# A change to a kernel

A Trainium2 kernel in Tile. Each change is traced through the code before it is run; then its result is given, and at the end why.

## The inputs

From the reference program:

~~~python
D_MODEL = 1024
BATCH = 1
SEQ = 512
DEPTH = 2
HEAD_DIM = 64
N_MIXERS = 4
GROUP_WIDTH = D_MODEL // N_MIXERS
RMS_EPS = 1e-6
ROPE_THETA = 500000.0
ROPE_DIM = HEAD_DIM // 4
NSA_HEADS = GROUP_WIDTH // HEAD_DIM
NSA_KV_DIM = HEAD_DIM
CMP_BLOCK = 32
CMP_STRIDE = 16
SEL_BLOCK = 64
SEL_TOP_N = 16
WINDOW = 512
SEL_Q_BLOCK = 64
WIN_Q_BLOCK = 128
FORCE_SCORE = 1e4
NSA_PROJ = GROUP_WIDTH + 6 * NSA_KV_DIM + 3 * NSA_HEADS
POOL_WINDOWS = (2, 4, 8, 16)
POOL_GROUP = GROUP_WIDTH // len(POOL_WINDOWS)
RWKV_HEADS = GROUP_WIDTH // HEAD_DIM
DECAY_LORA = 64
AAA_LORA = 64
MV_LORA = 32
GATE_LORA = 160
RWKV_GN_EPS = 64e-5
RWKV_PROJ = 3 * GROUP_WIDTH + DECAY_LORA + AAA_LORA + GATE_LORA
DIL_HEADS = GROUP_WIDTH // HEAD_DIM
DIL_PATTERNS = ((128, 1), (512, 4), (2048, 16))
DIL_Q_BLOCK = 128
DIL_PROJ = 3 * GROUP_WIDTH
IN_WIDTH = NSA_PROJ + GROUP_WIDTH + RWKV_PROJ + DIL_PROJ
N_EXPERTS = 16
N_EXPERT_GROUPS = 4
EXPERTS_PER_GROUP = N_EXPERTS // N_EXPERT_GROUPS
~~~

The reference program's inputs, by name, type and shape:

~~~text
x: float32 [1, 512, 1024]
c: float32 [1, 1024]
positions: int32 [1, 512]
ada_w: float32 [2, 1024, 6144]
ada_b: float32 [2, 6144]
norm_mix_g: float32 [2, 1024]
norm_ffn_g: float32 [2, 1024]
w_in: float32 [2, 1024, 2732]
w_out: float32 [2, 1024, 1024]
nsa_q_norm: float32 [2, 64]
nsa_k_norm: float32 [2, 3, 64]
nsa_cmp_pe: float32 [2, 2, 32, 64]
nsa_cmp_w1: float32 [2, 2, 2048, 64]
nsa_cmp_w2: float32 [2, 2, 64, 64]
pool_w: float32 [2, 4, 64, 64]
pool_scale: float32 [2, 256]
rwkv_mu: float32 [2, 1056]
rwkv_w0: float32 [2, 256]
rwkv_w2: float32 [2, 64, 256]
rwkv_a0: float32 [2, 256]
rwkv_a2: float32 [2, 64, 256]
rwkv_g2: float32 [2, 160, 256]
rwkv_k_k: float32 [2, 256]
rwkv_k_a: float32 [2, 256]
rwkv_r_k: float32 [2, 4, 64]
rwkv_ln_w: float32 [2, 256]
rwkv_ln_b: float32 [2, 256]
rwkv_v0: float32 [1, 256]
rwkv_v1: float32 [1, 256, 32]
rwkv_v2: float32 [1, 32, 256]
dil_q_norm: float32 [2, 64]
dil_k_norm: float32 [2, 64]
router_w: float32 [1024, 16]
router_b: float32 [16]
moe_w_gate: float32 [2, 16, 1024, 256]
moe_w_up: float32 [2, 16, 1024, 256]
moe_w_down: float32 [2, 16, 256, 1024]
~~~

## The kernel

This version passes the check below. Parts that the changes do not touch are left out, as marked.

~~~python
import math
from contextlib import ExitStack
from types import SimpleNamespace
import numpy as np
import concourse.bass as bass
import concourse.tile as tile
from concourse import mybir
from concourse._compat import with_exitstack
F32 = mybir.dt.float32
F32R = mybir.dt.float32r
BF = mybir.dt.bfloat16
I32 = mybir.dt.int32
U32 = mybir.dt.uint32
AF = mybir.ActivationFunctionType
OP = mybir.AluOpType
AX = mybir.AxisListType
PSUM = bass.MemoryType.PSUM
DRAM = bass.MemoryType.DRAM
L, D, S = 2, 1024, 512
# ... lines 20 to 31 stand in the diff
K_D, V_D = Q_D + 256, Q_D + 512
def _r(a, n):
    return list(range(a, a + n))
CHUNKS = {
    "c0": _r(Z_R, 256) + _r(Z_K, 256),
    "c1": _r(Z_V, 256) + _r(Z_W, 128) + _r(Z_G, 128),
    "c2": _r(UP, 256) + _r(KC, 128),
    "t0": _r(Q_A, 256) + _r(KS, 64) + _r(KW, 64) + _r(VS, 64) + _r(VW, 64),
    "t1": _r(Q_D, 256) + _r(K_D, 256),
    "t2": _r(V_D, 256) + _r(GL, 12) + _r(Z_G + 128, 32),
}
def _const_tables():
    p = np.arange(128)[:, None]
    t = {}
    t["ident"] = (p == np.arange(128)[None]).astype(np.float32)
    key = np.arange(512)[None]
# ... lines 48 to 98 left out
_PO = {}
# ... lines 100 to 104 left out
def pack(inp):
# ... lines 106 to 134 left out
    a["pcol"] = np.ascontiguousarray(np.concatenate([pc[k] for k, _ in PCOLS], 2))
# ... lines 136 to 155 left out
class _Clock:
    SEM = 130.0
    def __init__(self, nc):
# ... lines 159 to 161 left out
        self.dma = self.mark = 0.0
        nc.push_inst_callback(self.see)
    def alloc(self, tag, bufs, tile_):
        live = self.pools.setdefault(tag, [])
        base = 0.0
        if len(live) == bufs:
            n = min(live, key=self.last)
            base = self.last(n)
            live.remove(n)
            self.acc.pop(n, None)
        live.append(tile_.name)
        self.acc[tile_.name] = [(0, 128, 0, 1 << 30, base, True)]
    def last(self, name):
        return max((a[4] for a in self.acc.get(name, ())), default=0.0)
# ... lines 176 to 187 left out
    def cost(eng, inst):
        o = inst.outs[0]
        shape = [int(n) for _, n in o.ap]
# ... lines 191 to 208 left out
    def see(self, inst):
# ... lines 210 to 218 left out
        t = self.free.get(eng, 0.0)
        mine = t
        for regs, write in ((rd, False), (wr, True)):
            for name, p0, p1, lo, hi in regs:
                for q0, q1, l2, h2, end, w in self.acc.get(name, ()):
                    if (write or w) and q0 < p1 and p0 < q1 and l2 < hi and lo < h2:
                        if end > t:
                            t = end
        if "DMA" in str(inst.opcode):
            self.free[eng] = mine + (1000.0 if eng == "Pool" else 50.0)
            sizes = [4 * float(np.prod([int(n) for _, n in x.ap])) for x in outs + ins]
# ... lines 230 to 235 left out
        self.mark = max(self.mark, end)
        for regs, write in ((rd, False), (wr, True)):
            for name, p0, p1, lo, hi in regs:
                lst = self.acc.setdefault(name, [])
                if write:
                    lst[:] = [a for a in lst if not (p0 <= a[0] and a[1] <= p1 and lo <= a[2] and a[3] <= hi)]
                lst.append((p0, p1, lo, hi, end, write))
                if len(lst) > 60:
                    del lst[:20]
        self.log[inst.name] = (t, end) if self.log is not None else None
    log = {}
    @property
    def pe(self):
        return self.free.get("PE", 0.0)
class _Flag:
    done, ready = False, 0.0
class _Side(_Flag):
    def __init__(self, gen):
        self.gen, self.ready, self.wait = gen, 0.0, None
# ... lines 255 to 263 stand in the diff
        self.clock.mark = s.ready
        try:
            s.wait = next(s.gen)
        except StopIteration:
            s.done = True
            self.sides.remove(s)
        s.ready = self.clock.mark
    def _able(self):
        r = []
        for s in self.sides:
            if s.wait is not None and s.wait.done:
                s.ready, s.wait = max(s.ready, s.wait.ready), None
            if s.wait is None:
                r.append(s)
        return r
    SHARE = 800.0
    def _run_ready(self, until=None):
        while until is None or self.clock.pe < until:
            for s in self._able():
                if s.ready <= self.clock.pe + 100:
# ... lines 284 to 287 left out
    def _first(self):
        able = self._able()
        assert able, "streams wait for each other"
        self._step(min(able, key=lambda s: s.ready))
    def run(self, main):
        for r in main:
            self._run_ready(self.clock.pe + self.SHARE)
            while r is not None and not r.done:
                self._first()
                self._run_ready()
        while self.sides:
            self._first()
@with_exitstack
def fused(ctx: ExitStack, tc: tile.TileContext, A, out, dbg=None):
    nc = tc.nc
    V, SC, PE, GP, SY = nc.vector, nc.scalar, nc.tensor, nc.gpsimd, nc.sync
    ep = ctx.enter_context
    cst = ep(tc.tile_pool(name="cst", bufs=1))
    lay = ep(tc.tile_pool(name="lay", bufs=1))
# ... lines 307 to 316 stand in the diff
    W = _Weaver(K)
# ... lines 318 to 323 stand in the diff
    def TI(name, w=64, dt=F32):
        return tip.tile([128, w], dt, name=name, tag="ti")
    def PA(name):
        t_ = pa.tile([128, 512], F32, name=name, tag="a")
        K.alloc("a", 4, t_)
        return t_
    def PB(name):
        t_ = pb.tile([128, 512], F32, name=name, tag="b")
        K.alloc("b", 3, t_)
        return t_
    def dump(name, ap):
        if dbg and name in dbg:
            GP.dma_start(dbg[name], ap)
    def row(src, off, n, parts=128):
        return bass.AP(tensor=src.tensor, offset=src.offset + off, ap=[[0, parts], [1, n]])
    def cgroup(name, tile_=None):
        n = _CN[name]
        t_ = tile_ if tile_ is not None else G("c_" + name)
        GP.dma_start(t_[:, :n], A["const_" + name])
        def get(k):
            g, o, w = _CO[k]
            assert g == name
            return t_[:, o:o + w]
        return get
# ... lines 348 to 356 left out
    def load_x(src, q=None):
        r = []
        for t in range(NT):
            x_ = G("x")
            (q or SY).dma_start(x_, src[t * 128:(t + 1) * 128])
            r.append(x_)
        return r
    def rsqrt(x_, out_, n):
        xh, t_ = TI("rq_xh", n), TI("rq_t", n)
# ... lines 366 to 369 left out
        for _ in range(3):
            V.tensor_tensor(t_, out_, out_, op=OP.mult)
            V.tensor_tensor(t_, t_, xh, op=OP.mult)
            V.scalar_tensor_tensor(out_, t_, 1.5, out_, op0=OP.add, op1=OP.mult)
# ... lines 374 to 376 left out
    class Stream:
        def __init__(self, units, depth, ahead=1, raw=False, pool=0):
# ... lines 379 to 381 left out
            self.loaded, self.ready = {}, {}
        def load(self, upto):
            while self.nl < min(upto, self.cap):
                src, w = self.u[self.nl]
                v = G("raw")[:, :2 * w].rearrange("p (a b) -> p a b", a=2)
                SY.dma_start(v, src)
                self.loaded[self.nl] = v
                self.nl += 1
        def presplit(self, upto):
            while self.ns < min(upto, len(self.u)):
# ... lines 392 to 395 left out
                split(v, h_, l_, GP if self.pool and self.ns % self.pool == 0 else V)
                self.ready[self.ns] = (h_, l_)
                self.ns += 1
        def get(self):
            i = self.i
            self.i += 1
            self.load(i + 1)
            if self.raw:
                self.load(i + 1 + self.depth)
                return self.loaded.pop(i)
            self.presplit(i + 1 + self.ahead)
            self.load(i + 1 + self.depth)
            return self.ready.pop(i)
# ... lines 409 to 429 left out
    GP.dma_start(cc_, A["c"])
# ... lines 431 to 437 left out
    GP.memset(MT, 0.0)
    GP.dma_start(MT[0:12], A["ada_b"][0])
    MA, MF = {}, {}
    ada_s = Stream([(A["ada_w"][l, 2 * v + jj, u], 512) for l, v in
                    [(0, v) for v in (1, 0, 2, 4, 3, 5)] + [(1, v) for v in (1, 0, 2, 4, 3, 5)]
                    for jj in range(2) for u in range(4)], 3, raw=True)
    def ada_first():
        for j in (2, 3, 0, 1):
            ps = pd.tile([128, 512], F32, name="ada", tag="d")
            for u in range(4):
                raw = ada_s.get()
                for i in range(2):
                    k = 2 * u + i
                    g = 32 * (k % 4)
                    PE.matmul(ps[g:g + 32], lhsT=zc[:, k, 31 - j:63 - j], rhs=raw[:, i],
                              start=k < 4, stop=k >= 4)
                if u == 3:
                    V.tensor_tensor(MT, MT, ps, op=OP.add)
                yield
    def ada(vs):
        for l, v in vs:
            m_ = G("ma", (2, 512))
            GP.memset(m_, 0.0)
            SY.dma_start(m_[0:1], A["ada_b"][l:l + 1, 2 * v:2 * v + 2])
            MA[l, v] = m_
            MF[l, v] = _Flag()
            for jj in range(2):
                for u in range(4):
                    raw = ada_s.get()
                    yield
                    for i in range(2):
                        SC.activation(raw[:, i], raw[:, i], AF.Copy, scale=zc[:, 2 * u + i, 31:32])
                        GP.tensor_tensor(m_[:, jj], m_[:, jj], raw[:, i], op=OP.add)
                    if jj == 1 and u == 3:
                        MF[l, v].done, MF[l, v].ready = True, K.mark
                    yield
    def brow(l, v, jj):
        p_ = PB("brow")
        PE.matmul(p_, lhsT=bc(one1, [128, 128]), rhs=MA[l, v][:, jj], start=True, stop=True)
# ... lines 477 to 483 left out
    def rope_tables():
        posi = TI("posi", 8, I32)
        GP.memset(posi, 0)
        pa_ = A["pos"]
        with nc.allow_non_contiguous_dma(reason="positions"):
            GP.dma_start(posi[:, 0:4], bass.AP(tensor=pa_.tensor, offset=pa_.offset, ap=[[1, 128], [128, 4]]))
            GP.dma_start(posi[0:31, 4:5], bass.AP(tensor=pa_.tensor, offset=pa_.offset + 31,
# ... lines 491 to 519 left out
    for t in range(NT):
# ... lines 521 to 536 left out
    def rms(xt, n=NT):
# ... lines 538 to 545 left out
    def params(l):
        P_ = pars[l] = SimpleNamespace()
        pc = lay.tile([128, NPC], F32, name="pc")
        GP.dma_start(pc, A["pcol"][l])
        def col(name, i=0, n=1):
            o, _ = _PO[name]
            return pc[:, o + i:o + i + n]
        pr = lay.tile([128, 384], F32, name="pr")
        GP.dma_start(pr, row(A["prow"], l * 1408, 384))
        lw_ = G("lw")
        GP.dma_start(lw_[:, 0:256], A["w2a2"][l])
        GP.dma_start(lw_[:, 256:512], A["g2"][l, 0:128])
        GP.dma_start(lw_[0:32, 512:768], A["g2"][l, 128:160])
        GP.dma_start(lw_[:, 768:896], A["poolw"][l])
        GP.dma_start(lw_[:, 896:960], A["cw2"][l])
        if l:
            GP.dma_start(lw_[32:64, 512:768], A["v2"])
            GP.dma_start(lw_[:, 960:1024], A["v1"])
# ... lines 564 to 573 left out
    def layer(l, xt, mixs, moes, nmixs):
# ... lines 575 to 581 left out
        if l == 0:
            P_.scaled()
            rs = rms(xt)
            for t in range(NT):
# ... lines 586 to 589 left out
        hH = [G("hH", (2, 512), F32R) for _ in range(4)]
        hL = [G("hL", (2, 512), F32R) for _ in range(4)]
        hf = [G("hf", (2, 512)) for _ in range(4)] if l == 0 else None
        def transposed(k):
            tp = PB("tp")
            for t in range(NT):
                PE.transpose(tp[:, t * 128:(t + 1) * 128], xt[t][:, k * 128:(k + 1) * 128], ident)
            return tp
        if l == 0:
# ... lines 599 to 606 left out
            yield W.spawn(ada_first())
            ada_s.cap = len(ada_s.u)
            mcv = mc[:, 0:16].rearrange("p (q j) -> p q j", q=4)
            for q in range(4):
                PE.matmul(mcv[:, q], lhsT=MT[:, q * 128:(q + 1) * 128], rhs=C("sel")[:, 0:4],
                          start=True, stop=True)
            V.scalar_tensor_tensor(A1.rearrange("p (j q) -> p q j", j=2), mcv[:, :, 2:4], 1.0,
                                   col("gmix", 0, 8).rearrange("p (j q) -> p q j", j=2),
                                   op0=OP.add, op1=OP.mult)
            V.tensor_copy(B1.rearrange("p (j q) -> p q j", j=2), mcv[:, :, 0:2])
        else:
            A1, B1 = P_.A1, P_.B1
        parts = [(hH[k // 2][:, k % 2], hL[k // 2][:, k % 2]) for k in range(8)]
        late = None
        for k in range(8):
            if l == 0:
# ... lines 623 to 629 stand in the diff
                V.tensor_scalar(f_, src, A1[:, k:k + 1], B1[:, k:k + 1], op0=OP.mult, op1=OP.add)
            SC.activation(parts[k][0], f_, AF.Copy)
            if late:
                V.tensor_tensor(late[2], late[0], late[1].bitcast(F32), op=OP.subtract)
            late = (f_,) + parts[k]
        V.tensor_tensor(late[2], late[0], late[1].bitcast(F32), op=OP.subtract)
        hH = [hH[k // 2][:, k % 2] for k in range(8)]
        hL = [hL[k // 2][:, k % 2] for k in range(8)]
        yield
        def cchunk(name, evac):
            n = len(CHUNKS[name])
            ps = [PA(name) for _ in range(n // 128)]
            for u in range(4):
                wh, wl = mixs.get()
                for c in range(n // 128):
                    cs_ = slice(c * 128, (c + 1) * 128)
                    for i in range(2):
                        k = 2 * u + i
                        mm3(ps[c], wh[:, i, cs_], wl[:, i, cs_], hH[k], hL[k], k == 0, k == 7)
                    if u == 3:
                        evac(c, ps[c])
                    yield
        def tchunk(name, evac):
            n = len(CHUNKS[name])
            ps = [PA(name) for _ in range(NT)]
            for u in range(4):
                wh, wl = mixs.get()
                for t in range(NT):
                    ts_ = slice(t * 128, (t + 1) * 128)
                    for i in range(2):
                        k = 2 * u + i
                        mm3(ps[t][:, :n], hH[k][:, ts_], hL[k][:, ts_], wh[:, i], wl[:, i],
                            k == 0, k == 7)
                    if u == 3:
                        evac(t, ps[t])
# ... lines 665 to 669 left out
        if l == 0:
            W.spawn(rope_tables())
# ... lines 672 to 683 left out
        R = cgroup("rwkv")
        rw = {}
        def rwkv_v():
            if l == 0:
                GP.tensor_copy(vfirst, zv)
                return
            vr = PB("vr")
            for i in range(2):
                PE.matmul(vr[32:64], lhsT=v1t[:, i], rhs=zv[:, i], start=i == 0, stop=i == 1)
            vrs = G("vrs", (2, 512))
            SC.activation(vrs[32:64, 0], vr[32:64], AF.Copy)
            for i in range(2):
                yield
                vq = PB("vq")
                PE.matmul(vq, lhsT=v2t[:, i * 128:(i + 1) * 128], rhs=vrs[32:64, 0], start=True, stop=True)
# ... lines 699 to 705 stand in the diff
        def rwkv_kk():
            sq = G("sq", (2, 512))
            for i in range(2):
                SC.activation(sq[:, i], zk[:, i], AF.Square, scale=col("kk", i))
            yield
            ss = PB("ss")
            ssv = ss[:, 0:16].rearrange("p (t h) -> p t h", t=4)
            for i in range(2):
                for t in range(NT):
                    PE.matmul(ssv[:, t, 2 * i:2 * i + 2], lhsT=sq[:, i, t * 128:(t + 1) * 128],
                              rhs=R("bones")[:, 0:128:64], start=True, stop=True)
            ssb, rkk = TI("ssb", 16), TI("rkk", 16)
            V.tensor_scalar(ssb, ss[:, 0:16], 1e-24, None, op0=OP.max)
            rsqrt(ssb, rkk, 16)
            rw["rkk"] = rkk
        def c64(ap):
            return ap.rearrange("p (c i) -> p c i", c=8)
        AR = [G("ar", (8, 2, 64)) for _ in range(2)]
        BK = [G("bk", (8, 2, 64)) for _ in range(2)]
        bv = G("bv", (2, 512))
        pcs = [lay.tile([128, 8], F32, name=f"pcs{i}") for i in range(2)]
        def rwkv_prep(i, kk_side, v_side):
# ... lines 728 to 747 left out
            for t in range(NT):
# ... lines 749 to 766 left out
            rw["bonus", i] = W.spawn(bonus(i, lw, k_, v_side))
# ... lines 768 to 774 left out
        LM = [G("lm", (8, 2, 64)) for _ in range(2)]
        RR = [G("rr", (8, 2, 64)) for _ in range(2)]
        Y, XX, TZ = G("Y", (2, 8, 64)), G("X", (2, 8, 64)), G("tz", (2, 8, 64))
        def inverse(par):
# ... lines 779 to 814 left out
            for lv in range(1, 6):
# ... lines 816 to 820 left out
                GP.memset(tsb, 0.0)
# ... lines 822 to 840 left out
                y_ = blocks(Y[:, par], 1)
                V.tensor_tensor(y_, y_, yps[:, 0:256].rearrange("p (a n b) -> p a n b", a=8, b=b), op=OP.add)
# ... lines 843 to 846 left out
        def tokens():
# ... lines 848 to 871 left out
            for f_ in lm_done:
                yield f_
# ... lines 874 to 884 left out
        def rwkv(kk_side, v_side):
            SC.activation(zwa[0:64], zwa[0:64], AF.Tanh)
            yield
            for s_ in [W.spawn(rwkv_prep(i, kk_side, v_side), front=True) for i in range(2)]:
                yield s_
            inv = [W.spawn(inverse(par), front=True) for par in range(2)]
            yield v_side
            tok = W.spawn(tokens())
# ... lines 893 to 897 left out
            def chunk_out(c):
# ... lines 899 to 905 left out
                if c:
                    o1 = [PB("o1") for _ in range(2)]
# ... lines 908 to 916 left out
            for c in range(8):
# ... lines 918 to 922 left out
                if c:
                    us = [PB("us") for _ in range(2)]
# ... lines 925 to 935 left out
                    for i in range(2):
                        GP.tensor_scalar(sd[:, i * 64:(i + 1) * 64], st[c][:, i * 64:(i + 1) * 64],
# ... lines 938 to 962 left out
                outs_.append(W.spawn(chunk_out(c)))
# ... lines 964 to 967 left out
            sq = G("sq", (2, 512))
            o4 = osb.rearrange("p t (h n) -> p (t h) n", n=64)
            for q in range(2):
# ... lines 971 to 974 left out
                SC.activation(sq[:, q], osb[:, 2 * q:2 * q + 2].rearrange("p a b -> p (a b)"), AF.Square)
                V.tensor_reduce(vs_[:, q * 8:(q + 1) * 8], sq[:, q].rearrange("p (g n) -> p g n", g=8),
# ... lines 977 to 984 left out
            for i in range(2):
                yield rw["bonus", i]
                tp = PB("otp")
                for t in range(NT):
                    PE.transpose(tp[:, t * 128:(t + 1) * 128], osb[:, t, i * 128:(i + 1) * 128], ident)
                y_ = sq[:, i]
                V.tensor_scalar(y_, tp, col("lnw", i), col("lnb", i), op0=OP.mult, op1=OP.add)
                V.tensor_tensor(y_, y_, bv[:, i], op=OP.add)
                V.tensor_tensor(y_, y_, gate[:, i], op=OP.mult)
            yield hdone
            mix_tiles(4)
            for i in range(2):
                split(sq[:, i], mixH[4 + i], mixL[4 + i])
        gate = G("gate", (2, 512))
        def rwkv_gate():
            for z_, n_ in ((zg, 128), (zgt_t, 32)):
                SC.activation(z_[:n_], z_[:n_], AF.Tanh, scale=0.5)
                V.tensor_scalar(z_[:n_], z_[:n_], 0.5, 0.5, op0=OP.mult, op1=OP.add)
# ... lines 1003 to 1010 left out
        def pool(pu):
            y_ = G("py", (2, 512))
            for i in range(2):
                u = pu[:, i]
                s2 = G("ps", (2, 512))
                s_, n_ = s2[:, 0], s2[:, 1]
# ... lines 1017 to 1019 left out
                if i:
                    for lag in (2, 4):
                        V.tensor_tensor(n_[:, lag:], s_[:, lag:], s_[:, 0:512 - lag], op=OP.add)
                        V.tensor_copy(n_[:, 0:lag], s_[:, 0:lag])
                        s_, n_ = n_, s_
                    lag = 8
                V.tensor_copy(n_[0:64], s_[0:64])
                V.tensor_tensor(n_[64:128, lag:], s_[64:128, lag:], s_[64:128, 0:512 - lag], op=OP.add)
                V.tensor_copy(n_[64:128, 0:lag], s_[64:128, 0:lag])
                m_ = s_
                V.scalar_tensor_tensor(m_, n_, C("invw")[:, i:i + 1], u, op0=OP.mult, op1=OP.subtract)
                fx = TI("fx", 16)
                V.tensor_tensor(fx, n_[:, 0:16], C("invc")[:, i * 16:(i + 1) * 16], op=OP.mult)
                V.tensor_tensor(m_[:, 0:16], fx, u[:, 0:16], op=OP.subtract)
                yield
                pp_ = PB("pp")
                for g in range(2):
                    gs_ = slice(64 * g, 64 * g + 64)
                    PE.matmul(pp_[gs_], lhsT=poolw[gs_, i], rhs=m_[gs_], start=True, stop=True)
                V.tensor_scalar(y_[:, i], pp_, col("psc", i), None, op0=OP.mult)
                yield
            yield hdone
            mix_tiles(2)
            for i in range(2):
                split(y_[:, i], mixH[2 + i], mixL[2 + i])
# ... lines 1045 to 1051 stand in the diff
                                sq[:, :ng * 64].rearrange("p (g c) -> p g c", g=ng), axis=AX.X, op=OP.add)
            V.tensor_scalar(msq, msq, 1.0 / 64, EPS, op0=OP.mult, op1=OP.add)
            rr = TI("rr", 4 * ng)
# ... lines 1055 to 1061 stand in the diff
                V.tensor_tensor(n3[:, 0:4], r3[:, 0:4], bc(rt[:, 0:4, None], [128, 4, 64]), op=OP.mult)
                if ng == 6:
                    for j in range(2):
                        V.scalar_tensor_tensor(n3[:, 4 + 2 * j:6 + 2 * j], bc(r3[:, 4 + j:5 + j], [128, 2, 64]),
                                               rt[:, 4 + j:5 + j], bc(pr[:, None, 64 + 64 * j:128 + 64 * j], [128, 2, 64]),
                                               op0=OP.mult, op1=OP.mult)
                    V.tensor_tensor(n3[:, 0:4], n3[:, 0:4], bc(pr[:, None, 0:64], [128, 4, 64]), op=OP.mult)
                else:
                    V.tensor_tensor(n3[:, 4:8], r3[:, 4:8], bc(rt[:, 4:8, None], [128, 4, 64]), op=OP.mult)
                    V.tensor_tensor(n3[:, 0:4], n3[:, 0:4], bc(pr[:, None, 192:256], [128, 4, 64]), op=OP.mult)
                    V.tensor_tensor(n3[:, 4:8], n3[:, 4:8], bc(pr[:, None, 256:320], [128, 4, 64]), op=OP.mult)
                rope(n3, 8, t)
                yield
                tp = PB("qt")
                for j in range(4):
                    PE.transpose(tp[:, j * 128:(j + 1) * 128], n_[:, j * 128:(j + 1) * 128], ident)
# ... lines 1078 to 1080 left out
                dst.append(q_[:, t % 2])
                yield
        def compress(kv):
            cps = PB("cps")
            for u in range(2):
                w1 = G("w1", (16, 64))
                SY.dma_start(w1, A["cw1"][l][:, u * 16:(u + 1) * 16])
                for t_ in range(16):
                    tk = u * 16 + t_
                    for j in range(2):
                        js = slice(64 * j, 64 * j + 64)
                        PE.matmul(cps[js, 0:33], lhsT=w1[js, t_], rhs=kv[js, tk:tk + 513:16], start=tk == 0,
# ... lines 1093 to 1132 left out
        v_side = W.spawn(rwkv_v())
        kk_side = W.spawn(rwkv_kk(), front=True)
        gate_side = _Flag()
        rk_side = W.spawn(rwkv(kk_side, v_side), front=True)
        pu, kv = G("pu", (2, 512)), G("kv")
        GP.dma_start(kv[:, 512:544], A["pe"][l])
        yield from cchunk("c2", lambda c, p: SC.activation((pu[:, 0], pu[:, 1], kv[:, 0:512])[c], p, AF.Copy))
        pool_side = W.spawn(pool(pu))
        cmp_side = W.spawn(compress(kv))
        vdt = [G("vdt") for _ in range(2)]
        vd = [vdt[t // 2][:, (t % 2) * 300:(t % 2) * 300 + 300] for t in range(NT)]
        vsw = [vdt[t // 2][:, 600 + (t % 2) * 128:728 + (t % 2) * 128] for t in range(NT)]
# ... lines 1145 to 1149 left out
        def post_t2():
            xp = PB("xgt")
            for t in range(NT):
# ... lines 1153 to 1159 left out
        W.spawn(post_t2(), front=True)
        W.spawn(ada([(l, v) for v in (2, 4, 3, 5)] + ([] if last else [(l + 1, 1), (l + 1, 0)])))
        QA, QD = [], []
        rawA = [G("rawA", (2, 512)) for _ in range(2)]
# ... lines 1164 to 1167 left out
        qa_side = W.spawn(qkprep(rawA, 6, QA))
        rawD = [G("rawD", (2, 512)) for _ in range(2)]
        yield from tchunk("t1", lambda t, p: SC.activation(rawD[t // 2][:, t % 2], p, AF.Copy))
        hdone.done = True
        qd_side = W.spawn(qkprep(rawD, 8, QD))
# ... lines 1173 to 1177 left out
        OA = {}
        def cmp_soft(i):
            sm = SM("scm")
            sm4 = sm.rearrange("p (r i c) -> p r i c", r=2, i=2)
            for par in range(2):
                pp = slice(64 * par, 64 * par + 64)
                s_ = PB("scp")
                for hp in range(2):
                    PE.matmul(s_[:, hp * 32:(hp + 1) * 32], lhsT=QA[i][pp, hp], rhs=kct[pp], start=True, stop=True)
# ... lines 1187 to 1193 left out
            if i == 0:
                V.tensor_tensor(sm3, sm3, bc(C("c01")[:, None, :], [128, 4, 32]), op=OP.mult)
            V.tensor_reduce(dn_, sm3, axis=AX.X, op=OP.add)
            V.tensor_scalar(dn_, dn_, 1e-30, None, op0=OP.max)
            V.reciprocal(dn_, dn_)
            V.tensor_tensor(dn_.rearrange("p (r i) -> p r i", r=2),
                            gates[:, i].rearrange("p (i r b) -> p r i b", i=2, r=2)[:, :, :, 0],
                            dn_.rearrange("p (r i) -> p r i", r=2), op=OP.mult)
            V.tensor_tensor(sm3, sm3, bc(dn_[:, :, None], [128, 4, 32]), op=OP.mult)
            return sm
        def cmp_out(i, sm):
            ctp = PB("ctp")
            PE.transpose(ctp[:, 0:128], sm, ident)
            cpt = SM("cpt")
            V.tensor_copy(cpt, ctp[:, 0:128])
# ... lines 1209 to 1215 stand in the diff
            n = (i + 1) * 128
            Q = QA if kind == 0 else QD
            kj = 2 + br if kind == 0 else 2 + hp
            mask = AC("causal" if kind == 0 else "logc")
            ss_ = [PA("s") for _ in range(2)]
            P = G("P", (2, 512))
            mx, den = TI("mx", 2), TI("den", 2)
            for kb in range(i + 1):
                for par in range(2):
                    pp = slice(64 * par, 64 * par + 64)
                    PE.matmul(ss_[par][:, kb * 128:(kb + 1) * 128], lhsT=Q[i][pp, hp], rhs=Q[kb][pp, kj],
                              start=True, stop=True)
            for par in range(2):
                V.tensor_tensor_reduce(P[:, par, :n], ss_[par][:, :n], mask[:, 512 - n:], 1.0, 3e38, op0=OP.add,
                                       op1=OP.min, accum_out=mx[:, par:par + 1])
# ... lines 1231 to 1234 left out
        def tpose(i, kind, hp, br, P, den):
# ... lines 1236 to 1248 left out
            if kind == 0:
                V.tensor_tensor(w_, gates[:, i, hp * 6 + 1 + br:hp * 6 + 5 + br:3], w_, op=OP.mult)
            return pt, w_
        def pv(i, kind, hp, br, pt, w_):
            o = PB("o")
            for par in range(2):
                for kb in range(i + 1):
                    vals = vsw[kb][:, 64 * br:64 * br + 64] if kind == 0 else \
                        vd[kb][:, (2 * hp + par) * 64:(2 * hp + par + 1) * 64]
                    PE.matmul(o[:, par * 64:(par + 1) * 64], lhsT=pt[:, par, kb * 128:(kb + 1) * 128], rhs=vals,
                              start=kb == 0, stop=kb == i)
            for par in range(2):
                dst = OA[i][:, kind * 256 + (2 * hp + par) * 64:kind * 256 + (2 * hp + par + 1) * 64]
# ... lines 1262 to 1266 left out
        def mixout(i):
            tp = PB("mtp")
            oa = OA.pop(i)
            for j in range(4):
                PE.transpose(tp[:, j * 128:(j + 1) * 128], oa[:, j * 128:(j + 1) * 128], ident)
# ... lines 1272 to 1278 left out
        def router_prep():
# ... lines 1280 to 1283 left out
            SY.dma_start(rwt, A["rw"])
            rbt = cm_[:, 256:272]
            SY.dma_start(rbt, row(A["rb"], 0, NE))
            RP.A2 = G("A2", (2, 512))
            SY.dma_start(RP.A2, row(A["prow"], l * 1408 + 384, 1024))
# ... lines 1289 to 1297 left out
            for jj in range(2):
                SC.activation(RP.g1s[:, jj], brow(l, 2, jj), AF.Copy)
# ... lines 1300 to 1318 left out
            for jj in range(2):
                yield
                V.scalar_tensor_tensor(RP.A2[:, jj], brow(l, 4, jj), 1.0, RP.A2[:, jj], op0=OP.add, op1=OP.mult)
                SC.activation(RP.B2[:, jj], brow(l, 3, jj), AF.Copy)
# ... lines 1323 to 1336 left out
        def finish(i, ps):
            for p in ps:
# ... lines 1339 to 1342 left out
        for j in range(0, len(pairs), 6):
            i = pairs[j][0]
            cmp = W.spawn(cmp_branch(i))
            for p in pairs[j:j + 6]:
                run_.append(W.spawn(pair(p, cmp)))
                yield
                if len(run_) >= 4:
                    yield run_[-4]
            fins.append(W.spawn(finish(i, run_[-6:])))
        prep_side = W.spawn(router_prep())
        for p in fins:
            yield p
        yield rk_side
        yield pool_side
        yield prep_side
        xt = RP.x
        MC = RP.MC
        h2d = dr.tile([S, D], F32, name=f"h2d{l}")
        yd = dr.tile([2 * S, D], F32, name=f"yd{l}")
        rsl = lay.tile([128, 4], F32, name="rsl")
        lgt = lay.tile([128, 64], F32, name="lgt")
# ... lines 1364 to 1378 stand in the diff
                          stop=k == 3)
            ls_ = lgt[:, t * 16:(t + 1) * 16]
            if q:
                V.tensor_tensor(ls_, ls_, lg[:, 0:16], op=OP.add)
            else:
                V.tensor_copy(ls_, lg[:, 0:16])
        def norm(g, after):
            ts = slice(2 * g, 2 * g + 2)
            ms = TI("ms", 2)
            V.tensor_tensor(ms, ms2[:, ts, 0], ms2[:, ts, 1], op=OP.add)
# ... lines 1389 to 1394 stand in the diff
            for t in (2 * g, 2 * g + 1):
                for j, eng in ((0, V), (1, GP)):
# ... lines 1397 to 1406 stand in the diff
        def route(g, normed):
            ts, cs = slice(2 * g, 2 * g + 2), slice(32 * g, 32 * g + 32)
            lg3 = lgt[:, cs].rearrange("p (t e) -> p t e", t=2)
            V.tensor_tensor(lg3, lg3, bc(rsl[:, ts, None], [128, 2, 16]), op=OP.mult)
            V.tensor_tensor(lg3, lg3, bc(RP.rbias[:, None, :], [128, 2, 16]), op=OP.add)
            aff, sel = TI("aff", 32), TI("sel", 32)
            SC.activation(aff, lgt[:, cs], AF.Tanh, scale=0.5)
            V.scalar_tensor_tensor(sel.rearrange("p (t e) -> p t e", t=2), aff.rearrange("p (t e) -> p t e", t=2),
                                   0.5, bc(RP.rb5[:, None, :], [128, 2, 16]), op0=OP.mult, op1=OP.add)
            sg4 = sel.rearrange("p (g e) -> p g e", e=4)
            prs = SM("prs")
            p6 = prs[:, 0:48].rearrange("p (g e) -> p g e", e=6)
            V.tensor_tensor(p6[:, :, 0:3], sg4[:, :, 0:3], sg4[:, :, 1:4], op=OP.add)
            V.tensor_tensor(p6[:, :, 3:5], sg4[:, :, 0:2], sg4[:, :, 2:4], op=OP.add)
            V.tensor_tensor(p6[:, :, 5], sg4[:, :, 0], sg4[:, :, 3], op=OP.add)
# ... lines 1422 to 1444 left out
                for u in range(t):
                    PE.matmul(rps[:, rs_], lhsT=oneb, rhs=mb[:, u * 16:(u + 1) * 16], start=False, stop=u == t - 1)
            V.scalar_tensor_tensor(dt_[:, ts, :, 1], o4[:, 1], float(S), dt_[:, ts, :, 3], op0=OP.mult, op1=OP.add)
            V.tensor_scalar(aff, aff, 0.5, 0.5, op0=OP.mult, op1=OP.add)
            V.tensor_tensor(aff, aff, mb[:, cs], op=OP.mult)
            V.scalar_tensor_tensor(rank[:, cs], rps[:, 0:32], 1.0, mb[:, cs], op0=OP.add, op1=OP.mult)
            gsum = TI("gsum", 2)
            V.tensor_reduce(gsum, aff.rearrange("p (t e) -> p t e", t=2), axis=AX.X, op=OP.add)
            V.reciprocal(gsum, gsum)
            V.tensor_tensor(dt_[:, ts, :, 2], aff.rearrange("p (t e) -> p t e", t=2),
                            bc(gsum[:, :, None], [128, 2, 16]), op=OP.mult)
            if g == 0:
                yield
                for e in range(4):
                    onehot(e, (0, 1), V)
# ... lines 1460 to 1470 stand in the diff
                    k = 2 * u + i
                    mm3(ps, mixH[k][:, ts_], mixL[k][:, ts_], wh[:, i], wl[:, i], k == 0, k == 7)
            if jj == 0:
                ps = [PA("wo") for _ in range(NT)]
                for u in range(4):
                    mixs.ahead = u + 1
                    w_ = mixs.get()
                    for t in range(NT):
                        part(ps[t], t, *w_, u)
                        if u == 3:
                            evac(t, ps[t])
                        yield
# ... lines 1483 to 1503 stand in the diff
            yield s_
        info = {}
        tki = lay.tile([128, 16], I32, name="tki")
        dsi = lay.tile([128, 16], I32, name="dsi")
        wt = lay.tile([128, 16], F32, name="wt")
        def slots(e0, e1):
            sps = PB("sps")
            for e in range(e0, e1):
                for t in range(NT):
                    s_ = (e - e0) * 4
                    PE.matmul(sps[:, s_:s_ + 4], lhsT=oh[e][:, t], rhs=dt_[:, t, e], start=t == 0, stop=t == 3)
                oh.pop(e)
                info[e] = (tki[:, e:e + 1], dsi[:, e:e + 1], wt[:, e:e + 1])
            s3 = sps[:, :4 * (e1 - e0)].rearrange("p (e c) -> p e c", c=4)
            V.tensor_copy(tki[:, e0:e1], s3[:, :, 0])
# ... lines 1519 to 1521 left out
        def gather(e):
            g_ = G("ga")
            GP.indirect_dma_start(out=g_, out_offset=None, in_=h2d,
# ... lines 1525 to 1534 left out
        def more_slots():
            for e in range(4, NE, 2):
                onehot(e, range(NT), GP)
                onehot(e + 1, range(NT), GP)
                yield
                slots(e, e + 2)
                SF[e].done, SF[e].ready = True, K.mark
# ... lines 1542 to 1553 left out
        def gateup(e, u):
# ... lines 1555 to 1557 left out
            wh, wl = moes.get()
# ... lines 1559 to 1577 left out
        def down(e):
            hl = act.pop(e)
            yo = G("yo")
            for jj in range(2):
                wh, wl = moes.get()
# ... lines 1583 to 1585 left out
                V.tensor_tensor(yo[:, jj * 512:(jj + 1) * 512], dp, g2s[:, jj], op=OP.mult)
            st_ = GP.indirect_dma_start(out=yd, out_offset=bass.IndirectOffsetOnAxis(ap=info[e][1], axis=0),
# ... lines 1588 to 1590 left out
            scat.append(st_)
        cmax = lay.tile([128, 1], I32, name="cmax")
        def counts():
            cnp = PB("cnt")
            for t in range(NT):
# ... lines 1596 to 1599 left out
        def overflow():
            over = nc.values_load(cmax[0:1, 0:1], min_val=0, max_val=S)
            with tc.If(over > 128):
                ec = lay.tile([128, 16], F32, name="ec")
                GP.iota(ec, pattern=[[1, 16]], base=0, channel_multiplier=0, allow_small_or_imprecise_dtypes=True)
                with tc.For_i(0, NE, 1) as e:
                    em, re_, t_ = TI("em", 16), TI("re_", 4), TI("ot")
                    V.tensor_scalar(em, ec, 0.0, None, op0=OP.is_equal)
                    V.tensor_scalar(ec, ec, 1.0, None, op0=OP.subtract)
                    t3 = t_.rearrange("p (t e) -> p t e", t=4)
                    V.tensor_tensor(t3, rank.rearrange("p (t e) -> p t e", t=4), bc(em[:, None, :], [128, 4, 16]),
                                    op=OP.mult)
                    V.tensor_reduce(re_, t3, axis=AX.X, op=OP.add)
                    d4, de = TI("d4"), TI("de", 16)
                    for t in range(NT):
                        dm = d4.rearrange("p (e c) -> p e c", e=16)
                        V.tensor_tensor(dm, dt_[:, t], bc(em[:, :, None], [128, 16, 4]), op=OP.mult)
                        V.tensor_reduce(de[:, t * 4:(t + 1) * 4], d4.rearrange("p (e c) -> p c e", e=16),
                                        axis=AX.X, op=OP.add)
                    g_, gT, aa_, yo = G("ga"), G("oeT", (8, 128)), G("ac", (2, 512)), G("yo")
                    ac, aT = aa_[:, 0], aa_[:, 1]
                    wts_ = [G("raw", (2, 512)) for _ in range(4)]
# ... lines 1622 to 1628 stand in the diff
                            PE.matmul(sps[:, 0:4], lhsT=oh[:, t], rhs=de[:, t * 4:(t + 1) * 4], start=t == 0,
                                      stop=t == 3)
                        sl = TI("osl", 4)
                        V.tensor_copy(sl, sps[:, 0:4])
                        tki, dsi = TI("otk", 1, I32), TI("ods", 1, I32)
                        V.tensor_copy(tki, sl[:, 0:1])
                        V.tensor_scalar(dsi, sl[:, 1:2], 8192.0, None, op0=OP.add)
                        GP.indirect_dma_start(out=g_, out_offset=None, in_=h2d,
                                              in_offset=bass.IndirectOffsetOnAxis(ap=tki, axis=0))
                        for q in range(2):
                            tp = PB("etp")
                            for kk in range(4):
                                k = q * 4 + kk
                                PE.transpose(tp[:, kk * 128:(kk + 1) * 128], g_[:, k * 128:(k + 1) * 128], ident)
                            V.tensor_copy(gT[:, 4 * q:4 * q + 4].rearrange("p a b -> p (a b)"), tp)
                        p = PA("gu")
                        for u in range(4):
                            wt_ = wts_[u]
                            SY.dma_start(wt_, A["w_gu"][l, bass.ds(e, 1), u].rearrange("o p a b -> (o p) a b"))
# ... lines 1648 to 1657 left out
                        for jj in range(2):
                            wt_ = wts_[jj]
                            SY.dma_start(wt_, A["w_dn"][l, bass.ds(e, 1), jj].rearrange("o p a b -> (o p) a b"))
# ... lines 1661 to 1664 left out
                            V.tensor_tensor(yo[:, jj * 512:(jj + 1) * 512], dp, g2s[:, jj], op=OP.mult)
                        GP.indirect_dma_start(out=yd, out_offset=bass.IndirectOffsetOnAxis(ap=dsi, axis=0),
# ... lines 1667 to 1678 left out
        for jj in range(2):
            SC.activation(g2s[:, jj], brow(l, 5, jj), AF.Copy)
        W.spawn(more_slots())
        etrans(0)
        for u in range(4):
            gateup(0, u)
            moes.load(moes.i + LOADS[2])
            yield
        cols_side = None
        for e in range(NE):
# ... lines 1689 to 1696 left out
            if e == 9 and not last:
                pars[l + 1].scaled()
                cols_side = W.spawn(next_cols())
# ... lines 1700 to 1720 left out
        for t in range(NT):
            y0, y1 = G("y0"), G("y1")
            SY.dma_start(y0, yd[t * 128:(t + 1) * 128])
            SY.dma_start(y1, yd[S + t * 128:S + (t + 1) * 128])
            ys.append((y0, y1))
# ... lines 1726 to 1738 left out
        for t, (y0, y1) in enumerate(ys):
            for y_ in (y0, y1):
                (GP if t == 2 else V).tensor_tensor(xt[t], xt[t], y_, op=OP.add)
            SY.dma_start((out if last else xs_d)[t * 128:(t + 1) * 128], xt[t])
# ... lines 1743 to 1746 left out
        xt = [xn[t] for t in range(NT)] if not last else None
        nxt.append(xt)
# ... lines 1749 to 1757 left out
    W.run(program())
# ... lines 1759 to 1773 left out
~~~

## The check

Each version is built for the chip and then run in the instruction-level simulator with its race detector on. The run must end, and the outputs must be finite and agree with the reference within bounds. A version can fail by a data race, a semaphore race, a deadlock, NaN or inf, wrong values, a read of memory that it has not written, or a refusal by the build. The simulator fills memory that was never written with NaN and refuses most reads of bytes that still belong to an earlier tile. Tile gives a tile its slot at its first write; tiles of one tag take their slots in the order in which the code first writes them, while other ready work may be reordered; a deadlock over slots is found when the kernel is built.

## Change 1, to the kernel above

~~~diff
--- before.py
+++ after.py
@@ -20,12 +20,12 @@
 NT = S // 128
 NE, DE = 16, 256
 NEG = -1e30
-NG = 41
+NG, NH = 39, 8
 EPS = 1e-6
 GN_EPS = 64e-5
 EH = math.exp(-0.5)
 BIG = 1e9
-LOADS = (8, 24, 14)
+LOADS = (3, 18, 12)
 Q_A, KC, VC, KS, VS, KW, VW, GL, UP, ZR = 0, 256, 320, 384, 448, 512, 576, 640, 652, 908
 Z_R, Z_K, Z_V, Z_W, Z_A, Z_G = ZR, ZR + 256, ZR + 512, ZR + 768, ZR + 832, ZR + 896
 Q_D = ZR + 1056
@@ -255,9 +255,9 @@
 class _Weaver:
     def __init__(self, clock):
         self.clock, self.sides = clock, []
-    def spawn(self, gen, front=False):
+    def spawn(self, gen, front=False, ready=0.0):
         s = _Side(gen)
-        s.ready = self.clock.pe
+        s.ready = max(self.clock.pe, ready)
         self.sides.insert(0 if front else len(self.sides), s)
         return s
     def _step(self, s):
@@ -307,10 +307,10 @@
     smp = ep(tc.tile_pool(name="smp", bufs=11))
     tip = ep(tc.tile_pool(name="tip", bufs=26))
     gp = ep(tc.tile_pool(name="gp", bufs=NG))
+    hp = ep(tc.tile_pool(name="hp", bufs=NH))
     pa = ep(tc.tile_pool(name="pa", bufs=4, space=PSUM))
     pd = ep(tc.tile_pool(name="pd", bufs=1, space=PSUM))
     pb = ep(tc.tile_pool(name="pb", bufs=3, space=PSUM))
-    ohp = ep(tc.tile_pool(name="ohp", bufs=4))
     dr = ep(tc.tile_pool(name="dr", bufs=1, space=DRAM))
     ep(tc.manual_schedule())
     K = _Clock(nc)
@@ -318,6 +318,10 @@
     def G(name, shape=(1024,), dt=F32):
         t_ = gp.tile([128] + list(shape), dt, name=name, tag="g")
         K.alloc("g", NG, t_)
+        return t_
+    def HG(name):
+        t_ = hp.tile([128, 512], F32, name=name, tag="h")
+        K.alloc("h", NH, t_)
         return t_
     def SM(name, w=128, dt=F32):
         return smp.tile([128, w], dt, name=name, tag="sm")
@@ -623,7 +627,7 @@
                 src = f_ = hf[k // 2][:, k % 2]
             else:
                 src = transposed(k)
-                f_ = G("hf1")[:, 0:512]
+                f_ = HG("hf1")
             if k % 2:
                 SC.activation(f_, src, AF.Identity, scale=A1[:, k:k + 1], bias=B1[:, k:k + 1])
             else:
@@ -699,7 +703,7 @@
                 sg = vrs[:, 1]
                 SC.activation(sg, vq, AF.Tanh, scale=0.5, bias=hv[:, 4 + i:5 + i])
                 V.tensor_scalar(sg, sg, 0.5, 0.5, op0=OP.mult, op1=OP.add)
-                df = G("df")[:, 0:512]
+                df = HG("df")
                 V.tensor_tensor(df, vfirst[:, i], zv[:, i], op=OP.subtract)
                 V.tensor_tensor(df, df, sg, op=OP.mult)
                 V.tensor_tensor(zv[:, i], zv[:, i], df, op=OP.add)
@@ -1045,7 +1049,7 @@
         def qkprep(raws, ng, dst):
             msq = TI("msq", 4 * ng)
             for t in range(NT):
-                sq = G("sq")
+                sq = HG("sq")
                 raw = raws[t // 2][:, t % 2]
                 SC.activation(sq[:, :ng * 64], raw[:, :ng * 64], AF.Square)
                 V.tensor_reduce(msq[:, t * ng:(t + 1) * ng],
@@ -1055,7 +1059,7 @@
             rsqrt(msq, rr, 4 * ng)
             yield
             for t in range(NT):
-                n_ = G("qn")[:, 0:512]
+                n_ = HG("qn")
                 n3 = n_.rearrange("p (g c) -> p g c", g=8)
                 r3 = raws[t // 2][:, t % 2].rearrange("p (g c) -> p g c", g=8)
                 rt = rr[:, t * ng:(t + 1) * ng]
@@ -1209,7 +1213,7 @@
             yield
             o = PB("ocmp")
             PE.matmul(o[:, 0:256], lhsT=cpt, rhs=VB, start=True, stop=True)
-            OA[i] = G("oa")[:, 0:512]
+            OA[i] = HG("oa")
             SC.activation(OA[i][:, 0:256], o[:, 0:256], AF.Copy)
             yield
         def soft(i, kind, hp, br):
@@ -1364,15 +1368,15 @@
         ms2 = lay.tile([128, 4, 2], F32, name="ms2")
         rank = lay.tile([128, 64], F32, name="rank")
         mb = lay.tile([128, 64], BF, name="mb")
-        hs = [G("h2") for _ in range(NT)]
-        oh = {}
+        hs = {}
+        oh, hsides = {}, {}
         def half(t, q):
-            xT_ = G("xT")[:, 0:512]
+            xT_ = HG("xT")
             tp = PB("tp2")
             for k in range(4):
                 PE.transpose(tp[:, k * 128:(k + 1) * 128], xt[t][:, (4 * q + k) * 128:(4 * q + k + 1) * 128], ident)
             V.tensor_copy(xT_, tp)
-            yield
+            yield hsides.get((t, q - 1))
             lg = PB("lg")
             for k in range(4):
                 PE.matmul(lg[:, 0:16], lhsT=xT_[:, k * 128:(k + 1) * 128], rhs=RP.rwa[:, 4 * q + k], start=k == 0,
@@ -1389,6 +1393,7 @@
             V.tensor_scalar(ms, ms, 1.0 / D, EPS, op0=OP.mult, op1=OP.add)
             rsqrt(ms, rsl[:, ts], 2)
             for t in (2 * g, 2 * g + 1):
+                hs[t] = G("h2")
                 SC.activation(hs[t], xt[t], AF.Copy, scale=rsl[:, t:t + 1])
             after.done, after.ready = True, K.mark
             yield
@@ -1397,10 +1402,10 @@
                     js = slice(j * 512, (j + 1) * 512)
                     eng.tensor_tensor(hs[t][:, js], hs[t][:, js], RP.A2[:, j], op=OP.mult)
                     eng.tensor_tensor(hs[t][:, js], hs[t][:, js], RP.B2[:, j], op=OP.add)
-                SY.dma_start(h2d[t * 128:(t + 1) * 128], hs[t])
+                GP.dma_start(h2d[t * 128:(t + 1) * 128], hs[t])
         def onehot(e, ts, eng):
             if e not in oh:
-                oh[e] = ohp.tile([128, 4, 128], F32, name="oh")
+                oh[e] = HG("oh").rearrange("p (a b) -> p a b", a=4)
             for t in ts:
                 eng.tensor_scalar(oh[e][:, t], MC("iota1"), rank[:, t * 16 + e:t * 16 + e + 1], None,
                                   op0=OP.is_equal)
@@ -1460,11 +1465,12 @@
         for jj in range(2):
             js = slice(jj * 512, (jj + 1) * 512)
             def evac(t, p_):
-                y_ = G("wo")[:, 0:512]
+                y_ = HG("wo")
+                K.mark = 0.0
                 V.tensor_tensor(y_, p_, RP.g1s[:, jj], op=OP.mult)
                 V.tensor_tensor(xt[t][:, js], xt[t][:, js], y_, op=OP.add)
                 SC.activation(PB("jk"), xt[t][:, js], AF.Square, accum_out=ms2[:, t, jj:jj + 1])
-                return W.spawn(half(t, jj), front=True)
+                hsides[t, jj] = W.spawn(half(t, jj), front=True, ready=K.mark)
             def part(ps, t, wh, wl, u):
                 ts_ = slice(t * 128, (t + 1) * 128)
                 for i in range(2):
@@ -1483,21 +1489,21 @@
                 moes.load(LOADS[0])
             else:
                 us = [mixs.get() for _ in range(4)]
-                hsides, rsides = [], []
+                rsides = []
                 for t in range(NT):
                     ps = PA("wo")
                     for u in range(4):
                         part(ps, t, *us[u], u)
                         yield
-                    hsides.append(evac(t, ps))
+                    evac(t, ps)
                     if t % 2:
                         normed = _Flag()
-                        W.spawn(norm(t // 2, normed), front=True)
+                        W.spawn(norm(t // 2, normed), front=True, ready=K.mark)
                         def routed(g, normed, waits):
                             for w_ in waits:
                                 yield w_
                             yield from route(g, normed)
-                        rsides.append(W.spawn(routed(t // 2, normed, hsides[-2:] + [normed] + rsides[-1:])))
+                        rsides.append(W.spawn(routed(t // 2, normed, [hsides[t - 1, 1], hsides[t, 1], normed] + rsides[-1:])))
                 del us, w_
         moes.load(LOADS[1])
         for s_ in rsides:
@@ -1622,7 +1628,7 @@
                     for _ in range(1, NT):
                         V.tensor_scalar(re_, re_, 128.0, None, op0=OP.subtract)
                         sps = PB("sps")
-                        oh = ohp.tile([128, 4, 128], F32, name="oh")
+                        oh = HG("oh").rearrange("p (a b) -> p a b", a=4)
                         for t in range(NT):
                             V.tensor_scalar(oh[:, t], MC("iota1"), re_[:, t:t + 1], None, op0=OP.is_equal)
                         for t in range(NT):
~~~

### Trace

1. The hunks, in order.
- `NG, NH = 39, 8`, `LOADS = (3, 18, 12)`: tag "g" loses 2 slots and fewer expert units are prefetched.
- `spawn` gains `ready`, which alters emission order only.
- New pool `hp`, 8 slots; pool `ohp` removed.
- New `HG`: [128, 512] F32 tiles, tag "h", drawn from `hp`.
- `hf1`, `df`, `sq`, `qn`, `oa`, `xT`, `wo` move from `G` to `HG`.
- `hs` and `hsides` become dicts; `half` yields `hsides.get((t, q - 1))`.
- `hs[t] = G("h2")` moves into `norm`; the `h2d` store moves from SY to GP.
- Both `oh` tiles move to `HG`, viewed as [128, 4, 128].
- `evac` sets `K.mark = 0.0` and records the side in `hsides`; `routed` waits on `hsides[t - 1, 1]`, `hsides[t, 1]`.

2. SBUF per partition. Removed: 2 × 4096 = 8192 B from `gp` and 4 × 2048 = 8192 B from `ohp`. Added: 8 × 2048 = 16384 B. The net change is 0 B.

3. Does the name `hp` clash with the head-pair index? `HG` is defined in `fused` and reads `hp.tile(...)` from the scope of `fused`. The printed rebindings are `for hp in range(2)` inside `cmp_soft` and the parameters of `soft`, `tpose` and `pv`. Each is local to its nested function. `cmp_branch` calls `HG("oa")`, and the lookup resolves in `fused` whoever the caller is. A loop in `layer` would bind a local of `layer`. The top-level lines of `fused` that are left out cannot be checked, and no printed one assigns `hp`.

4. Shapes. `sq[:, :ng * 64]` spans 384 columns for ng = 6 and 512 for ng = 8, both within 512. The reduce reads the same columns that the Square wrote. `qn` is viewed with g = 8 as 8 × 64 = 512. `OA[i]` is written at `kind * 256 + (2 * hp + par) * 64`, whose largest start is 256 + 192 = 448, ending at 512. `oh` is 4 × 128 = 512 F32, the earlier shape. All these tiles are SBUF F32 as before, so GP writing `oh` in `more_slots` touches no PSUM.

5. `hs[t]` after the move. `SC.activation(hs[t], xt[t], AF.Copy, ...)` writes all 1024 columns directly after the allocation, and the second loop of `norm` reads only t = 2g, 2g+1. The GP store is F32 to F32, a plain copy that SWDGE may issue. The gather that reads `h2d` now shares the GP queue. The Trainium skill, "DMA: Bandwidth & Descriptors", states that a shared queue does not order a write before a later read. The order rests on `h2d` being a pool tile, `dr.tile([S, D], F32, ...)`, whose accesses Tile tracks with semaphores. The norm lines between the hunks are left out.

6. `half` ordering. For q = 0 the key (t, −1) is absent, `get` returns None, and the yield is a plain one. For q = 1 the side waits on `hsides[t, 0]`, which was set in the jj = 0 pass. `V.tensor_copy(ls_, lg...)` is therefore emitted before `V.tensor_tensor(ls_, ls_, lg...)`. With the new `ready` delay that yield is what keeps `lgt` written before it is added to. No wait cycle arises, since `half(t, 0)` waits on nothing.

7. Does the `ready` delay let a reader be emitted before its writer? `half(t, 0)` reads `xt[t][:, 0:512]`, which the jj = 0 `evac` has already emitted. The jj = 1 `evac` writes columns 512:1024 only. `norm(g)` is spawned after `evac(t, ps)` for t = 1 and t = 3, so `ms2[:, ts, 1]` is already emitted. `routed` waits on both q = 1 halves and on `normed` before it touches `lgt` and `rsl`. `rsides[-1:]` keeps g = 0 ahead of g = 1. In `PB("jk")` the write and the allocation sit in one statement, so no PSUM tile is held across the new wait: `tp` is drained before the yield and `lg` is allocated after it.

8. Tag "h" in the mixer phase, 8 slots. `hf1` (layer 1): trip k writes `f_` and the `late` subtraction frees that of k − 1, so at most 2 are live on k = 1 through k = 7. `df` and `sq` are written and last read with no yield between. `qn` is held across one yield per `qkprep` side, 2 at most. `OA[i]` lives until `mixout(i)`, 4 at most. The worst sum is 4 + 2 + 1 transient = 7, within 8.

9. Tag "h" around the output projection. All `OA` tiles are released in emission order by `for p in fins: yield p`. `wo` is transient. `xT` is held across the yield in `half`. Could 8 halves plus the one-hots be live together? `route(0)` starts after `half(0,1)` and `half(1,1)` finish, which implies `half(0,0)` and `half(1,0)` finished. It then takes `oh[0..3]`, 4 slots held until `slots` has read them. The remaining possible holders are `xT` of (2,0), (3,0), (2,1), (3,1), and `wo`.
- At `evac(3)` of jj = 1, `half(3,1)` is not yet spawned: 4 + 3 + `wo` = 8.
- After it `wo` has its last reader emitted: 4 + 4 = 8.
- Before `route(0)`: up to 7 `xT` + `wo` = 8, or 8 `xT`.
The worst case fits exactly, and no ninth tile needs a reader that is emitted later.

10. `more_slots` takes 2 tiles per trip (e = 4,5 … 14,15), with `slots(e, e + 2)` emitted before the next pair: at most 4 + 2 = 6. In `overflow` the loop body writes three `oh` tiles in turn, each read by its own matmuls. By then no "h" tile has a later printed reader, so the slots are available to the loop.

11. Tag "g" drops from 41 to 39. In the mixer phase `OA` (up to 4) and `qn` (up to 2) leave the pool. Early in `layer`, before `qkprep`, only `hf1` and `df` leave, so relief there is smaller than 2 slots in layer 0. That phase holds `hH`, `hL`, `hf` (12 tiles), `xt` and stream tiles, but several allocations are left out and the peak cannot be formed. In the projection phase the first prefetch falls from 8 to 3, and the later values fall 24 → 18 and 14 → 12, at least matching the 2 lost slots. `hs` was first written in `norm` already, so its slot timing is unchanged, and `xT` and `wo` have left.

12. Weighing. No printed line shows a race, an unwritten read, an illegal operand or a changed value. The riskiest new access is the add into `lgt` under the delayed spawn, closed by `yield hsides.get((t, q - 1))`. The residual risks, in order: a slot deadlock at build on tag "g" with 39 slots, whose peak depends on lines left out; then tag "h", whose worst count of 8 equals `NH`. Neither follows from the printed code, so the forecast is a pass.

Verdict before the run: it passes the check (chance of passing: 70 in 100).

### Result

The version passed the check.

## Why change 1 passed

A near version read memory that it had not written, or went out of bounds:

~~~text
RuntimeError: Attempt to read data for sbuf tensor lgt_4026 (id: 496) accessed memory that's uninitialized
~~~

From that version to this one:

~~~diff
--- before.py
+++ after.py
@@ -1370,5 +1370,5 @@
         mb = lay.tile([128, 64], BF, name="mb")
         hs = {}
-        oh = {}
+        oh, hsides = {}, {}
         def half(t, q):
             xT_ = HG("xT")
@@ -1377,5 +1377,5 @@
                 PE.transpose(tp[:, k * 128:(k + 1) * 128], xt[t][:, (4 * q + k) * 128:(4 * q + k + 1) * 128], ident)
             V.tensor_copy(xT_, tp)
-            yield
+            yield hsides.get((t, q - 1))
             lg = PB("lg")
             for k in range(4):
@@ -1471,5 +1471,5 @@
                 V.tensor_tensor(xt[t][:, js], xt[t][:, js], y_, op=OP.add)
                 SC.activation(PB("jk"), xt[t][:, js], AF.Square, accum_out=ms2[:, t, jj:jj + 1])
-                return W.spawn(half(t, jj), front=True, ready=K.mark)
+                hsides[t, jj] = W.spawn(half(t, jj), front=True, ready=K.mark)
             def part(ps, t, wh, wl, u):
                 ts_ = slice(t * 128, (t + 1) * 128)
@@ -1490,5 +1490,5 @@
             else:
                 us = [mixs.get() for _ in range(4)]
-                hsides, rsides = [], []
+                rsides = []
                 for t in range(NT):
                     ps = PA("wo")
@@ -1496,5 +1496,5 @@
                         part(ps, t, *us[u], u)
                         yield
-                    hsides.append(evac(t, ps))
+                    evac(t, ps)
                     if t % 2:
                         normed = _Flag()
@@ -1504,5 +1504,5 @@
                                 yield w_
                             yield from route(g, normed)
-                        rsides.append(W.spawn(routed(t // 2, normed, hsides[-2:] + [normed] + rsides[-1:])))
+                        rsides.append(W.spawn(routed(t // 2, normed, [hsides[t - 1, 1], hsides[t, 1], normed] + rsides[-1:])))
                 del us, w_
         moes.load(LOADS[1])
~~~

The weakest place is the two-part sum into `lgt` in `half`. `V.tensor_copy(ls_, lg[:, 0:16])` (q = 0) is the first printed write of those 16 columns, and `V.tensor_tensor(ls_, ls_, lg[:, 0:16], op=OP.add)` (q = 1) reads them.

The rule comes from the code: the weaver steps a side only when it has no open wait, and otherwise goes by `s.ready`. Emission order between two sides, once both are spawned, is therefore fixed only by a yielded wait. This change delays each half with `ready=K.mark`, and `front=True` puts `half(t, 1)` ahead of an unfinished `half(t, 0)` in `sides`.

`yield hsides.get((t, q - 1))` closes this. `evac` records each side in `hsides[t, jj]`, so the q = 1 side reaches its add only after the q = 0 side is done. For q = 0 the key is absent and nothing is awaited.

The near version has the delay with a plain `yield`, and its message names `lgt_4026` as read while uninitialized. The reader is likely the add, emitted before the copy; the message names neither the instruction nor t. The earlier passing kernel also had the plain `yield`. There `s.ready = self.clock.pe` likely let each q = 0 side finish first, by timing and not by a wait.

On a chip (not run) the late copy would overwrite the q = 1 term.

The trace in hindsight. Step 6 decided it: it named the yield on `hsides.get((t, q - 1))` as what keeps `lgt` written before the add under the `ready` delay. Two side remarks of the trace are false, and neither bears on the outcome. Step 3 says that `cmp_branch` calls `HG("oa")`, but the printed call stands in `cmp_out`. Step 5 says that the `norm` lines between the hunks are left out, but both loop headers there are printed.

The pass settles both doubts of step 12 for this build: 39 slots of tag "g" and 8 of tag "h" gave no slot deadlock. It also clears the `hp` name doubt of step 3.

Steps 8 and 9 rested on left-out lines for the release of `OA`, and the calls of `slots` that release `oh[0..3]` are not printed. Step 10 assumed no unprinted later reader of an "h" tile. Step 11 could not form the peak.

To carry over. When a change delays the start of interleaved instruction streams, find each buffer that one stream initialises and another accumulates into. Check that an explicit wait, not the earlier timing, puts the first write ahead of the add.
